# A change to a kernel

A Trainium2 kernel in Tile. Each change is traced through the code before it is run; then its result is given, and at the end why.

## The inputs

From the reference program:

~~~python
D_MODEL = 2048
BATCH = 1
SEQ = 256
DEPTH = 1
CHUNK = 64
QUERY_BLOCK = 128
SB_HEADS = 8
SB_HEAD_DIM = 128
MLA_HEADS = 8
MLA_NOPE_DIM = 128
MLA_ROPE_DIM = 64
MLA_V_DIM = 128
MLA_Q_RANK = 768
MLA_KV_RANK = 512
N_BRANCHES = 2
D_FF = -(-8 * D_MODEL // (3 * 256)) * 256
ROPE_THETA = 10000.0
NORM_EPS = 1e-6
NEG_INF = -1e30
SB_WIDTH = SB_HEADS * SB_HEAD_DIM
MLA_QK_DIM = MLA_NOPE_DIM + MLA_ROPE_DIM
IN_WIDTHS = [SB_WIDTH, SB_WIDTH, SB_WIDTH, MLA_Q_RANK, MLA_KV_RANK, MLA_ROPE_DIM, N_BRANCHES * D_MODEL]
D_IN = int(sum(IN_WIDTHS))
IN_OFFSETS = [int(o) for o in np.cumsum(IN_WIDTHS)[:-1]]
DA_HEADS = 4
DA_HD = 64
DA_W = DA_HEADS * 2 * DA_HD
SW_HEADS = 8
SW_KV = 2
SW_HD = 64
WINDOW = 128
SW_QW = SW_HEADS * SW_HD
SW_KW = SW_KV * SW_HD
MB_HEADS = 8
MB_HD = 64
MB_W = MB_HEADS * MB_HD
MB_BLOCK = 256
MB_TOPK = 3
MB_CHUNK = 32
Q_BLOCK = 128
N_BUCKETS = 32
MAX_DIST = 128
N_ATT_HEADS = DA_HEADS + SW_HEADS + MB_HEADS
N_BRANCH = 3
D_FF_2 = 5632
CONV_W = 3
def setup_inputs(seed=0):
    out = dict(first_inputs(seed))
    for name, value in second_inputs(seed + 1).items():
        if name != "x":
            out[name + "_2"] = value
    return out
def setup_inputs(seed=0):
    import zlib
    import numpy as np
    out = dict(_drawn_inputs(seed))
    spreads = {}
    factors = {'lam_q1_2': 153.881,
     'lam_k1_2': 2.769,
     'diff_subln_g_2': 18.718,
     'sinks_2': 44.238,
     'pre_mix_g_2': 3.103,
     'post_mix_g_2': 5.252,
     'pre_ffn_g_2': 4.31,
     'post_ffn_g_2': 68.028,
     'conv_b_2': 4.388,
     'lam_q2_2': 8.0,
     'lam_k2_2': 7.381}
    for name, (base, spread) in spreads.items():
        noise = np.random.default_rng([zlib.crc32(name.encode()), seed]).standard_normal(out[name].shape)
        drawn = base * np.exp(spread * noise) if base else spread * noise
        out[name] = __import__('jax').numpy.asarray(drawn.astype(out[name].dtype))
    for name, factor in factors.items():
        out[name] = (out[name] * factor).astype(out[name].dtype)
    return out
~~~

## The kernel

This version passes the check below. Parts that the changes do not touch are left out, as marked.

~~~python
import math
from contextlib import ExitStack
import numpy as np
import concourse.bass as bass
import concourse.bacc as bacc
import concourse.tile as tile
from concourse import mybir
from concourse.bass_utils import run_bass_kernel_spmd
F32 = mybir.dt.float32
F32R = mybir.dt.float32r
BF16 = mybir.dt.bfloat16
I32 = mybir.dt.int32
AF = mybir.ActivationFunctionType
OP = mybir.AluOpType
PSUM = bass.MemoryType.PSUM
P = 128
T = 256
NT = T // P
D = 2048
KD = D // P
FF = 5632
KF = FF // P
EPS = 1e-6
BIG = 1e30
LAM_INIT = 0.8 - 0.6 * math.exp(-0.3 * 0)
MAGIC = 1.5 * 2.0**23
def _two_pi():
    parts, rest = [], 2 * math.pi
    for i in range(4):
        step = 2.0 ** (-9 - 12 * i)
        c = math.floor(rest / step) * step
        parts.append(c)
        rest -= c
    return parts
TWO_PI = _two_pi()
G_BUFS = 64
PIECE = 1024
LOOK_DMA = 7
LOOK_SPLIT = 3
class Groups:
    def __init__(self):
        self.names, self.arrays, self.sizes = {}, {}, {}
    def add(self, key, w, col_groups):
        flat, where, off = [], [], 0
        k = w.shape[0] // P
        w3 = w.reshape(k, P, w.shape[1])
        for cols in col_groups:
            width = sum(b - a for a, b in cols)
            offs = []
            pk = PIECE // width
            for k0 in range(0, k, pk):
                kn = min(pk, k - k0)
                part = np.concatenate([w3[k0 : k0 + kn, :, a:b] for a, b in cols], axis=2)
                flat.append(np.ascontiguousarray(part.transpose(1, 0, 2)).reshape(-1))
                offs.append((off, k0, kn))
                off += P * kn * width
            where.append((width, offs))
        self.arrays["w_" + key] = np.concatenate(flat)
        self.sizes[key] = where
def heads(a, n, step, width, off=0):
    return [(a + i * step + off, a + i * step + off + width) for i in range(n)]
def span(a, n, w=512):
    return [[(a + i * w, a + (i + 1) * w)] for i in range(n)]
def column(v):
    return np.ascontiguousarray(v.reshape(-1, P).T)
def lay_out(x):
    g = Groups()
    w1 = x["w_in"][0]
    g.add(
        "in1",
        w1,
        [[(3072, 3584)], [(3584, 3840), (4352, 4416)], [(3840, 4352)]]
        + span(2048, 2) + span(0, 4, 256) + span(1024, 4, 256) + span(4416, 16, 256),
    )
    uq = [heads(384 * i, 2, 192, 128) for i in range(4)] + [heads(0, 8, 192, 64, 128)]
    g.add("uq", x["w_uq"][0], uq)
    ukv = [heads(h * 256, 2, 256, 128) for h in (0, 2, 4, 6)] + [heads(h * 256, 4, 256, 128, 128) for h in (0, 4)]
    g.add("ukv", x["w_ukv"][0], ukv)
    g.add("osb", x["w_o_sb"][0], span(0, 8, 256))
    g.add("omla", x["w_o_mla"][0], span(0, 8, 256))
    g.add("out1", x["w_out"][0], span(0, 4))
    both = [[(i * P, i * P + P), (FF + i * P, FF + i * P + P)] for i in range(KF)]
    g.add("gu", x["w_gate_up"][0], both)
    g.add("dn1", x["w_down"][0], span(0, 4))
    w2 = x["w_in_2"][0]
    swq = [[(1536 + h * 64, 1536 + h * 64 + 64) for i in ii for h in (i, 4 + i)] for ii in ((0, 1), (2, 3))]
    g.add(
        "in2",
        w2,
        span(0, 4, 256) + span(1024, 1) + swq + [[(2048, 2304)]]
        + span(2304, 4, 256) + span(3328, 1) + span(3840, 24, 256),
# ... lines 92 to 120 left out
    )
    a["lams"] = np.ascontiguousarray(
        np.concatenate([x["lam_q1_2"][0], x["lam_k1_2"][0], x["lam_q2_2"][0], x["lam_k2_2"][0], x["sinks_2"][0]])
    ).reshape(1, -1)
# ... lines 125 to 129 left out
def consts(a):
# ... lines 131 to 139 left out
    a["c_freq"] = np.tile(inv_freq(half)[None, :], (P, 1))
# ... lines 141 to 148 left out
def inv_freq(half):
    bits = FREQ_BITS
    assert len(bits) == half
    return np.array(bits, np.uint32).view(np.float32)
FREQ_BITS = [
# ... lines 154 to 158 left out
BUCKET_EDGES = [
# ... lines 160 to 162 left out
def rel_bucket(d):
    return np.searchsorted(np.array(BUCKET_EDGES), d, side="right") - 1
class Group:
    def __init__(self, key, idx, act, evac, kind="w", pre=None, hook=None, after=None):
        self.key, self.idx, self.act, self.evac = key, idx, act, evac
        self.kind, self.pre, self.hook, self.after = kind, pre, hook, after
        self.twin = self.of = self.ps = self.started = None
class Net:
    def __init__(self, ctx, tc, dram, sizes, colpos, out):
        self.tc, self.nc = tc, tc.nc
        self.dram, self.sizes, self.colpos, self.out = dram, sizes, colpos, out
        pool = lambda name, bufs, **k: ctx.enter_context(tc.tile_pool(name=name, bufs=bufs, **k))
# ... lines 175 to 177 left out
        self.mpool = pool("m", 4)
        self.gpool = pool("g", G_BUFS)
        self.pm = pool("pm", 4, space=PSUM)
        self.pa = pool("pa", 4, space=PSUM)
# ... lines 182 to 186 left out
    def name(self, s):
        self.n += 1
        return f"{s}_{self.n}"
    def g(self, s="g", dt=F32, shape=(P, 512)):
        return self.gpool.tile(list(shape), dt, tag="g", name=self.name(s))
    def pair(self, s):
        t = self.g(s, F32R)
        return t[:, 0:T], t[:, T : 2 * T], t
    def aux(self, s="aux"):
        return self.pa.tile([P, 512], F32, tag="aux", name=self.name(s))
    def small(self, w=2, s="st"):
        t = self.spool.tile([P, 16], F32, tag="st", name=self.name(s))
        return t[:, 0:w]
    def const(self, shape, s, dt=F32):
        return self.cpool.tile(list(shape), dt, name=s)
    def col(self, name, i):
        c = self.colpos[name] + i
        return self.colv[:, c : c + 1]
    def add_side(self, gens):
        self.queue.extend(gens)
    def step(self, width=2):
        while len(self.active) < width and self.queue:
            self.active.append(self.queue.pop(0))
        if self.active:
            gen = self.active.pop(0)
            try:
                next(gen)
                self.active.append(gen)
            except StopIteration:
                pass
    def drain_side(self):
        self.flush_tail()
        while self.active or self.queue:
            self.step()
    def add_tail(self, gen, after=None):
        self.tail.append((gen, after))
    def tail_step(self):
        old, self.tail = self.tail, []
        for gen, after in old:
            try:
                next(gen)
                self.tail.append((gen, after))
            except StopIteration:
                if after:
                    after()
    def flush_tail(self):
        while self.tail:
            self.tail_step()
    def load_piece(self, i):
# ... lines 236 to 244 left out
        raw = self.wpool.tile([P, PIECE], F32, tag="raw", name=self.name("raw"))
# ... lines 246 to 248 left out
    def load_x(self, j):
        for t in range(NT):
            c = slice(j * 512, (j + 1) * 512)
            self.nc.sync.dma_start(self.res[:, t, c], self.dram["x_nat"][:, t, c])
    def split_piece(self, i):
        raw, n, kn, width = self.raws.pop(i)
        hi = self.wpool.tile([P, PIECE], F32R, tag="hi", name=self.name("hi"))
        lo = self.wpool.tile([P, PIECE], F32R, tag="lo", name=self.name("lo"))
        self.nc.scalar.copy(hi[:, :n], raw[:, :n])
        self.nc.vector.tensor_tensor(lo[:, :n], raw[:, :n], hi[:, :n].bitcast(F32), op=OP.subtract)
        self.wts[i] = tuple(t[:, :n].rearrange("p (k c) -> p k c", k=kn) for t in (hi, lo)) + (width,)
    def load_ahead(self, i):
        while self.dma_at < min(len(self.order), i + LOOK_DMA + 1):
            self.load_piece(self.dma_at)
            self.dma_at += 1
    def split_ahead(self, i):
        while self.split_at < min(len(self.order), i + LOOK_SPLIT + 1):
            self.split_piece(self.split_at)
            self.split_at += 1
    def pieces(self, g):
        return len(self.sizes[g.key][g.idx][1])
    def run(self, groups):
# ... lines 271 to 280 left out
        slot = 0
        for i, (g, kp) in enumerate(self.order):
            self.load_ahead(i)
            if kp == 0:
                if g.pre:
                    g.pre()
                g.ps = [self.pm.tile([P, 512], F32, tag="mm", name=self.name("mm")) for _ in range(2)]
# ... lines 288 to 294 left out
                slot += 1
            if last:
                gen = g.evac(g.ps)
                if gen is not None:
                    self.add_tail(gen, g.after)
                elif g.after:
                    g.after()
            self.tail_step()
            self.step()
    def hook_of(self, g):
        return g.hook or (g.of.hook if g.of else None)
    def multiply(self, g, kp, wt, last):
        hi, lo, width = wt
        kn, ps = hi.shape[1], g.ps
        k0 = self.sizes[g.key][g.idx][1][kp][1]
        for kk in range(kn):
            xh, xl, both = g.act(k0 + kk)
            end = last and kk == kn - 1
            jobs = []
            nw = {"w": width // P, "a": 0, "m": 1}[g.kind]
            for n in range(nw):
                cs = slice(n * P, (n + 1) * P)
                jobs.append((n * 512, 2 * T, hi[:, kk, cs], both, False))
                jobs.append((n * 512 + T, T, lo[:, kk, cs], xh, end))
            cn = width - nw * P
            if cn:
                for t in range(NT):
                    ts = slice(t * P, (t + 1) * P)
                    o = t * 512 if g.kind == "a" else 512 + t * cn
                    for w, x in ((hi, xh), (lo, xh), (hi, xl)):
                        jobs.append((o, cn, x[:, ts], w[:, kk, nw * P :], end and x is xl))
            for o, on, lhs, rhs, stop in jobs:
                start = o // 512 not in g.started
                g.started.add(o // 512)
                self.nc.tensor.matmul(
                    ps[o // 512][:, o % 512 : o % 512 + on], lhsT=lhs, rhs=rhs, start=start, stop=stop, skip_group_check=True
                )
class Blocks(Net):
    def setup(self):
        nc, d = self.nc, self.dram
        self.cmat = self.const([P, 768], "cmat")
        self.colv = self.const([P, d["colv"].shape[1]], "colv")
        self.ident = self.cmat[:, 0:128]
        self.low = self.cmat[:, 128:256]
        self.neg1 = self.cmat[:, 256:384]
        self.mla_mask = self.cmat[:, 512:768]
        self.ident_bf = self.const([P, P], "ident_bf", BF16)
        self.strict_bf = self.const([P, P], "strict_bf", BF16)
        self.mhalf = self.const([P, 2], "mhalf")
        self.ones = self.const([P, 1], "ones")
        self.res = self.const([P, NT, D], "res")
        self.rbc = self.const([P, T], "rbc")
        self.rbq = self.const([P, T], "rbq")
        self.sums = self.const([P, NT, 4], "sums")
        self.pos = self.const([P, NT], "pos", I32)
        self.lams = self.const([P, 264], "lams")
        self.freq = self.g("freq")[:, 0:32]
        nc.scalar.preload_act_table_set("trig_and_small")
        nc.sync.dma_start(self.ident, d["c_mat"][:, 0:128])
        nc.scalar.dma_start(self.colv[:, 0:KD], d["colv"][:, 0:KD])
        nc.gpsimd.dma_start(self.pos, d["pos"])
        nc.gpsimd.dma_start(self.freq, d["c_freq"])
        nc.gpsimd.dma_start(self.lams, d["lams"][0:1, :].partition_broadcast(P))
        nc.vector.memset(self.mhalf, -0.5)
        nc.vector.memset(self.ones, 1.0)
    def cast_masks(self):
        self.nc.vector.tensor_copy(self.ident_bf, self.ident)
        self.nc.vector.tensor_copy(self.strict_bf, self.cmat[:, 384:512])
    def rstd(self, ss, n, w=NT):
        y, r = self.small(w), self.small(w, "r")
        self.nc.vector.tensor_scalar(y, ss, 1.0 / n, EPS, op0=OP.mult, op1=OP.add)
        self.nc.gpsimd.tensor_tensor(r, y, self.mhalf[:, 0:w], op=OP.pow)
        return r
    def sum_sq(self, src, acc):
        junk = self.g("junk")
        self.nc.scalar.activation(junk[:, 0 : src.shape[-1]], src, AF.Square, accum_out=acc)
    def stats(self, j):
        for t in range(NT):
            self.sum_sq(self.res[:, t, j * 512 : (j + 1) * 512], self.sums[:, t, j : j + 1])
    def total(self, n):
        ss = self.small()
        self.nc.vector.tensor_reduce(ss, self.sums, axis=mybir.AxisListType.X, op=OP.add)
        return self.rstd(ss, n)
    def diagonal(self, r):
        diag = self.mpool.tile([P, T], F32, tag="m", name=self.name("dg"))
        for t in range(NT):
            self.nc.vector.tensor_scalar(
                diag[:, t * P : (t + 1) * P], self.ident, r[:, t : t + 1], -1.0, op0=OP.mult, op1=OP.mult
            )
        return diag
    def broadcast_r(self, diag, qscale):
        nc = self.nc
        ps = self.aux("rb")
        nc.tensor.matmul(ps[:, 0:T], lhsT=self.neg1, rhs=diag, start=True, stop=True)
        nc.scalar.copy(self.rbc, ps[:, 0:T])
        if qscale is not None:
            nc.vector.tensor_scalar(self.rbq, ps[:, 0:T], qscale, None, op0=OP.mult)
    def split_act(self, dst, src, scale=None):
        nc = self.nc
        hi, lo = dst[0:2]
        if scale is None:
            nc.scalar.copy(hi, src)
            nc.vector.tensor_tensor(lo, src, hi.bitcast(F32), op=OP.subtract)
        else:
            nc.scalar.activation(hi, src, AF.Copy, scale=scale)
            nc.vector.scalar_tensor_tensor(lo, src, scale, hi.bitcast(F32), op0=OP.mult, op1=OP.subtract)
    def normed_tile(self, k, gname):
        ps = self.aux("tr")
        for t in range(NT):
            self.nc.tensor.transpose(ps[:, t * P : (t + 1) * P], self.res[:, t, k * P : (k + 1) * P], self.ident)
        u = self.pair("u")
        self.split_act(u, ps[:, 0:T], self.col(gname, k))
        return u
    def load_rows(self, i):
        self.gain = [self.g("gain") for _ in range(4)]
        for j in range(4):
            src = self.dram["rows"][i : i + 1, j * 512 : (j + 1) * 512].partition_broadcast(P)
            self.nc.gpsimd.dma_start(self.gain[j], src)
    def post_evac(self, j):
        def f(ps):
            tiles = [self.g("mg") for _ in range(NT)]
            for t in range(NT):
                self.sum_sq(ps[t], self.sums[:, t, j : j + 1])
                v = 1 - t
                self.nc.vector.tensor_tensor(tiles[v], ps[v], self.gain[j], op=OP.mult)
            self.gain[j] = None
            self.mg[j] = tiles
        return f
    def residual(self, j, r, t, half=None, dve=True):
        h = self.res[:, t, j * 512 : (j + 1) * 512]
        m = self.mg[j][t]
        if half is not None:
            h, m = (x[:, half * 256 : half * 256 + 256] for x in (h, m))
        if dve:
            self.nc.vector.scalar_tensor_tensor(h, m, r[:, t : t + 1], h, op0=OP.mult, op1=OP.add)
        else:
            self.nc.scalar.activation(m, m, AF.Copy, scale=r[:, t : t + 1])
            self.nc.gpsimd.tensor_tensor(h, h, m, op=OP.add)
    def renorm(self, first, gname, qscale, update=True, twin=None):
        self.u = [None] * KD
        if twin:
            first.twin, twin.of = twin, first
        units = {0: 1, 1: 2, 3: 3} if twin else {0: 1, 2: 2, 4: 3}
        sums = {1: 0, 3: 1, 4: 2, 5: 3}
        def unit(q):
            if update and q == 0:
                for half in range(2):
                    for t in range(NT):
                        self.residual(q, self.rpost, t, half)
            for k in range(4 * q, 4 * q + 4):
                self.u[k] = self.normed_tile(k, gname)
        def pre():
            self.r_ready = False
            if update:
                self.rpost = self.total(D)
            unit(0)
            ready(1)
        def ready(q):
            if update and q < 4:
                self.residual(q, self.rpost, 1, dve=False)
                self.residual(q, self.rpost, 0)
        def late():
            for q in range(4):
                self.stats(q)
                yield
            self.rpre = self.total(D)
            yield from broadcast()
        def broadcast():
            diag = self.diagonal(self.rpre)
            yield
            self.broadcast_r(diag, qscale)
            self.r_ready = True
        def hook(p):
            if p in units:
                unit(units[p])
                ready(units[p] + 1)
            if p == 5 and twin:
                self.add_tail(late())
            if not twin:
                if p in sums:
                    self.stats(sums[p])
                if p == 6:
                    self.rpre = self.total(D)
                if p == 7:
                    self.add_tail(broadcast())
        first.pre, first.hook = pre, hook
    def put_o(self, ps, name, scale=None):
        o = self.pair(name)
        self.split_act(o, ps[:, 0:T], scale)
        return o
    def stick_head(self, h):
        nc = self.nc
        q, k = self.sq[h], self.sk[h]
        v = [self.sv[h // 4][t][:, (h % 4) * P : (h % 4) * P + P] for t in range(NT)]
        z = self.aux("z")
        nc.tensor.matmul(z[:, 0:T], lhsT=k[:, 0:P], rhs=q, start=True, stop=False, skip_group_check=True)
        nc.tensor.matmul(z[:, T:384], lhsT=k[:, P:T], rhs=q[:, P:T], start=False, stop=False, skip_group_check=True)
        for c in (0, T):
            nc.tensor.matmul(z[:, c : c + P], lhsT=self.ident_bf, rhs=self.strict_bf, start=False, stop=False, skip_group_check=True)
        zz = z[:, 0:384]
        a = self.g("a")[:, 0:384]
        nc.scalar.activation(a, zz, AF.Abs)
        nc.scalar.activation(a, a, AF.Exp, scale=-1.0)
        nc.scalar.activation(a, a, AF.Ln, bias=self.ones)
        sp = self.g("sp")[:, 0:384]
        nc.vector.scalar_tensor_tensor(sp, zz, 0.0, a, op0=OP.max, op1=OP.add)
        yield
        nc.tensor.matmul(zz, lhsT=self.low, rhs=sp, start=False, stop=False, skip_group_check=True)
        nc.tensor.matmul(z[:, P:T], lhsT=self.neg1, rhs=sp[:, T:384], start=False, stop=True, skip_group_check=True)
        w = self.g("w")[:, 0:384]
        nc.scalar.activation(w, zz, AF.Exp)
        yield
        self.o_sb[h] = self.put_o(self.weigh(v, w), "osb")
    def weigh(self, v, w, ps=None, rows=slice(0, P)):
        nc = self.nc
        ps = self.aux("o") if ps is None else ps
        nc.tensor.matmul(ps[rows, 0:T], lhsT=v[0], rhs=w[:, 0:T], start=True, stop=False, skip_group_check=True)
        nc.tensor.matmul(ps[rows, P:T], lhsT=v[1], rhs=w[:, T:384], start=False, stop=True, skip_group_check=True)
        return ps
    def scores(self, parts, mask, floor=None):
        nc = self.nc
        s = self.aux("s")
        for c, w, qs, start in ((0, T, slice(P, T), True), (T, P, slice(0, P), False)):
            for i, (q, k) in enumerate(parts):
                nc.tensor.matmul(
                    s[:, c : c + w], lhsT=q[:, qs], rhs=k[:, 0:w], start=start and i == 0,
                    stop=i == len(parts) - 1, skip_group_check=True,
                )
        e = self.g("e")
        mn = self.small()
        for i, (c, w) in enumerate(((0, T), (T, P))):
# ... lines 526 to 528 left out
            )
        if floor is not None:
            nc.vector.tensor_scalar(mn, mn, floor, None, op0=OP.min)
        sm = self.small()
# ... lines 533 to 537 left out
    def divide(self, e, c):
        for i, (a, w) in enumerate(((0, T), (T, P))):
            self.nc.vector.tensor_scalar(e[:, a : a + w], e[:, a : a + w], c[:, i : i + 1], None, op0=OP.mult)
    def turn(self, e):
        nc = self.nc
        ps = self.aux("pt")
        for dst, src in ((0, 2), (1, 0), (2, 1)):
            nc.tensor.transpose(ps[:, dst * P : (dst + 1) * P], e[:, src * P : (src + 1) * P], self.ident)
        pt = self.g("pt")[:, 0:384]
        nc.vector.tensor_copy(pt, ps[:, 0:384])
        return pt
    def inverse(self, sm):
        c = self.small()
        self.nc.vector.reciprocal(c, sm)
        return c
    def mla_head(self, h):
        b = slice(64 * (h % 2), 64 * (h % 2) + 64)
        parts = [(self.mq[h], self.mk[h]), (self.mqr[h // 2][b], self.kr[b])]
        e, _, sm = self.scores(parts, self.mla_mask)
        self.divide(e, self.inverse(sm))
        yield
        w = self.turn(e)
        yield
        v = [self.mv[h // 4][t][:, (h % 4) * P : (h % 4) * P + P] for t in range(NT)]
        self.o_mla[h] = self.put_o(self.weigh(v, w), "omla")
    def bias_tile(self, h):
        m = self.mpool.tile([P, T], F32, tag="m", name=self.name("m"))
        src = bass.AP(self.bias.tensor, self.bias.offset + h * P * 384 + 127, [[383, P], [1, T]])
        self.nc.gpsimd.dma_start(m, src)
        return m
    def diff_head(self, h):
# ... lines 569 to 589 left out
        v = [self.dv[t][:, h * P : (h + 1) * P] for t in range(NT)]
        ps = self.aux("on")
        for j, (lhs, val, start) in enumerate(((w[:, 0:P], v[0], True), (w[:, P:T], v[0], False), (w[:, T:384], v[1], False))):
            c = P * min(j, 1)
            nc.tensor.matmul(ps[:, c : c + P], lhsT=lhs, rhs=val, start=start, stop=j != 1, skip_group_check=True)
        ss = self.small()
        for t in range(NT):
            self.sum_sq(ps[:, t * P : (t + 1) * P], ss[:, t : t + 1])
        r = self.rstd(ss, P)
        on = self.g("on")
        for t in range(NT):
            nc.vector.tensor_scalar(on[:, t * P : (t + 1) * P], ps[:, t * P : (t + 1) * P], r[:, t : t + 1], None, op0=OP.mult)
        yield
        po = self.aux("ot")
        for t in range(NT):
            nc.tensor.transpose(po[:, t * P : (t + 1) * P], on[:, t * P : (t + 1) * P], self.ident)
        self.o_a[h] = self.put_o(po, "oa", self.subg)
    def soft_pair(self, qs, ks, masks, vs, out, i, name, floors=None, sinks=None):
# ... lines 608 to 622 left out
        for j in range(2):
            ws.append(self.turn(es[j]))
            yield
        ps = self.aux("o")
        for j in range(2):
            self.weigh(vs[j], ws[j], ps, slice(64 * j, 64 * j + 64))
        out[i] = self.put_o(ps, name)
    def evac_rows(self, store, i, scale=None):
        def f(ps):
            tiles = []
            for t in range(NT):
                o = self.g("nat")
                if scale is None:
                    self.nc.scalar.copy(o, ps[t])
                else:
                    self.nc.scalar.activation(o, ps[t], AF.Copy, scale=self.rpre[:, t : t + 1])
                tiles.append(o)
            store[i] = tiles
        return f
    def gather(self, ps, name, scale=None, n=2):
        nc = self.nc
        low, o = self.g("low"), self.g(name)
        for i in range(n):
            c = slice(i * T, (i + 1) * T)
            a, b = ps[i][:, 0:T], ps[i][:, T : 2 * T]
            if scale is None:
                nc.scalar.copy(low[:, c], b)
                nc.vector.tensor_tensor(o[:, c], a, low[:, c], op=OP.add)
            else:
                nc.scalar.mul(low[:, c], b, scale)
                nc.vector.scalar_tensor_tensor(o[:, c], a, scale, low[:, c], op0=OP.mult, op1=OP.add)
        return o
    def scale_r(self, o, rb, n=2):
        o3 = o[:, 0 : n * T].rearrange("p (n t) -> p n t", n=n)
        self.nc.gpsimd.tensor_tensor(o3, o3, rb[:, None, :].to_broadcast([P, n, T]), op=OP.mult)
    def gathered(self, ps, name, rb, n=2):
        o = self.gather(ps, name, n=n)
        yield
        while not self.r_ready:
            yield
        self.scale_r(o, rb, n)
        return o
    def evac_cols(self, store, i, mult):
        def f(ps):
            if mult is None or isinstance(mult, float):
                o = self.gather(ps, "tr", mult)
            else:
                o = yield from self.gathered(ps, "tr", mult)
            for n in range(2):
                store[2 * i + n] = o[:, n * T : (n + 1) * T]
            store["pair", i] = o
        return f
    def rope_tables(self):
        nc = self.nc
        posf = self.const([P, NT], "posf")
        for _ in range(10):
            yield
        nc.vector.tensor_copy(posf, self.pos)
        self.cast_masks()
        self.trig = self.const([P, 2, NT * 32], "trig")
        r, n, nh = (self.g("rp")[:, 0 : NT * 32] for _ in range(3))
        for t in range(NT):
            nc.vector.tensor_scalar(r[:, t * 32 : (t + 1) * 32], self.freq, posf[:, t : t + 1], None, op0=OP.mult)
        def rounded(dst, src, scale):
            nc.vector.tensor_scalar(dst, src, scale, MAGIC, op0=OP.mult, op1=OP.add)
            nc.vector.tensor_scalar(dst, dst, MAGIC, None, op0=OP.subtract)
        def take(m, c):
            nc.vector.scalar_tensor_tensor(r, m, -c, r, op0=OP.mult, op1=OP.add)
        rounded(n, r, 1.0 / (2 * math.pi))
        rounded(nh, n, 1.0 / 2048)
        nc.vector.scalar_tensor_tensor(n, nh, -2048.0, n, op0=OP.mult, op1=OP.add)
        for c in TWO_PI:
            take(nh, 2048.0 * c)
            take(n, c)
        rounded(n, r, 1.0 / (2 * math.pi))
        for c in TWO_PI[:3]:
            take(n, c)
        lim = 3.1415925
        nc.vector.tensor_scalar(r, r, -lim, lim, op0=OP.max, op1=OP.min)
        a = self.g("rp")[:, 0 : NT * 32]
        half = self.const([P, 1], "halfpi")
        nc.vector.memset(half, math.pi / 2)
        nc.scalar.activation(self.trig[:, 0], r, AF.Sin)
        nc.scalar.activation(a, r, AF.Abs)
        nc.scalar.activation(self.trig[:, 1], a, AF.Sin, bias=half, scale=-1.0)
    def rotate(self, dst, src, t, n):
        nc = self.nc
        a, b = (self.g("ro")[:, 0 : n * 64].rearrange("p (h x j) -> p h x j", h=n, x=2) for _ in range(2))
        for o, which in ((a, 1), (b, 0)):
            f = self.trig[:, which, t * 32 : (t + 1) * 32][:, None, None, :].to_broadcast([P, n, 2, 32])
            nc.vector.tensor_tensor(o, src, f, op=OP.mult)
        nc.vector.tensor_tensor(dst[:, :, 0], a[:, :, 0], b[:, :, 1], op=OP.subtract)
        nc.vector.tensor_tensor(dst[:, :, 1], a[:, :, 1], b[:, :, 0], op=OP.add)
    def latents(self):
        nc = self.nc
        qa, qb, kv = self.lat["qa"], self.lat["qb"], self.lat["kv"]
        ss = self.small(2 * NT + NT)
        for t in range(NT):
            self.sum_sq(qa[t], ss[:, t : t + 1])
            self.sum_sq(qb[t][:, 0:256], ss[:, NT + t : NT + t + 1])
            self.sum_sq(kv[t], ss[:, 2 * NT + t : 2 * NT + t + 1])
        nc.vector.tensor_tensor(ss[:, 0:NT], ss[:, 0:NT], ss[:, NT : 2 * NT], op=OP.add)
        rq, rk = self.rstd(ss[:, 0:NT], 768), self.rstd(ss[:, 2 * NT :], 512)
        kr = self.g("kr")
        for t in range(NT):
            for src, r in ((qa[t], rq), (qb[t][:, 0:256], rq), (kv[t], rk)):
                nc.vector.tensor_scalar(src, src, r[:, t : t + 1], None, op0=OP.mult)
            for c in range(2):
                dst = kr[:, t * P + 64 * c : t * P + 64 * c + 64].rearrange("p (h x j) -> p h x j", h=1, x=2)
                self.rotate(dst, qb[t][:, 256:320].rearrange("p (h x j) -> p h x j", h=1, x=2), t, 1)
        for _ in range(4):
            yield
        cols = [(qa, c, "qn", c) for c in range(4)] + [(qb, c, "qn", 4 + c) for c in range(2)]
        cols += [(kv, c, "kvn", c) for c in range(4)]
        self.ql, self.kl = [], []
        for i, (src, c, gname, k) in enumerate(cols):
            ps = self.aux("lt")
            for t in range(NT):
                nc.tensor.transpose(ps[:, t * P : (t + 1) * P], src[t][:, c * P : (c + 1) * P], self.ident)
            u = self.pair("lat")
            self.split_act(u, ps[:, 0:T], self.col(gname, k))
            (self.ql if gname == "qn" else self.kl).append(u)
            if i % 2:
                yield
        ps = self.aux("lt")
        for t in range(NT):
            nc.tensor.transpose(ps[:, t * P : (t + 1) * P], kr[:, t * P : (t + 1) * P], self.ident)
        self.kr = self.const([P, T], "krt")
        nc.scalar.copy(self.kr, ps[:, 0:T])
    def evac_qb(self, ps):
        tiles = []
        for t in range(NT):
            o = self.g("qb")
            self.nc.scalar.activation(o[:, 0:320], ps[t][:, 0:320], AF.Copy, scale=self.rpre[:, t : t + 1])
            tiles.append(o)
        self.lat["qb"] = tiles
    def evac_qrope(self, ps):
        self.qrot = []
        for t in range(NT):
            o = self.g("qrot")
            form = lambda x: x.rearrange("p (h x j) -> p h x j", h=8, x=2)
            self.rotate(form(o), form(ps[t]), t, 8)
            self.qrot.append(o)
    def turn_qrope(self):
        for i in range(4):
            if i % 2 == 0:
                o = self.g("qrt")
                ps = self.aux("qt")
            c = (i % 2) * T
            for t in range(NT):
                self.nc.tensor.transpose(ps[:, c + t * P : c + (t + 1) * P], self.qrot[t][:, i * P : (i + 1) * P], self.ident)
            self.mqr[i] = o[:, c : c + T]
            if i % 2:
                self.nc.scalar.mul(o, ps, -(192.0 ** -0.5))
                yield
    def split_pair(self, src, store, i):
        hi, lo = self.g("hh", F32R), self.g("hl", F32R)
        self.split_act((hi, lo), src)
        for n in range(2):
            c = slice(n * T, (n + 1) * T)
            store[2 * i + n] = (hi[:, c], lo[:, c], None)
    def sigmoids(self, gates, bname, n):
        for p in range(n):
            while ("pair", p) not in gates:
                yield
            for i in (2 * p, 2 * p + 1):
                self.nc.scalar.activation(gates[i], gates[i], AF.Sigmoid, bias=self.col(bname, i))
            if p % 2:
                yield
    def branch_evac(self, b, j, nb, gates):
        nc = self.nc
        def evac(ps):
# ... lines 795 to 797 left out
            yield
            nc.gpsimd.tensor_tensor(g, g, y, op=OP.mult)
            if not b:
                return
            yield
            nc.gpsimd.tensor_tensor(g, g, gates["pair", p - 8], op=OP.add)
            if b < nb - 1:
                return
# ... lines 806 to 808 left out
    def swiglu_evac(self, i):
        nc = self.nc
        def f(ps):
            o = yield from self.gathered(ps, "gu", self.rbc)
            yield
            g, u = o[:, 0:T], o[:, T : 2 * T]
            nc.scalar.activation(g, g, AF.Silu)
            yield
            nc.gpsimd.tensor_tensor(g, g, u, op=OP.mult)
            yield
            self.h[i] = self.pair("h")
            self.split_act(self.h[i], g)
        return f
    def conv_evac(self, i):
        nc = self.nc
        def f(ps):
# ... lines 825 to 838 left out
            nc.scalar.activation(g, g, AF.Gelu_apprx_tanh)
            yield
            nc.gpsimd.tensor_tensor(g, g, v, op=OP.mult)
            yield
            self.h[i] = self.pair("h")
            self.split_act(self.h[i], g)
        return f
    def ffn(self, key_up, key_dn, evac, gname, row):
        self.h = [None] * KF
        ups = [Group(key_up, i, lambda k: self.u[k], evac(i)) for i in range(KF)]
        self.renorm(ups[0], gname, None, twin=ups[1])
        dns = [Group(key_dn, j, lambda k: self.h[k], self.post_evac(j), "a") for j in range(4)]
        dns[0].pre = lambda: self.load_rows(row)
        return ups + dns
    def mix_out(self, branches, gates, key_out, row):
        self.mix = [None] * KD
        gs = []
        for j in range(8):
            for b, (key, o) in enumerate(branches):
                gs.append(Group(key, j, lambda k, o=o: o[k], self.branch_evac(b, j, len(branches), gates)))
        outs = [Group(key_out, j, lambda k: self.mix[k], self.post_evac(j), "a") for j in range(4)]
        outs[0].pre = lambda: self.load_rows(row)
        return gs, outs
    def block1(self):
        nc = self.nc
        u = lambda k: self.u[k]
        self.lat, self.sv, self.mv = {}, {}, {}
        self.sq, self.sk, self.mq, self.mk, self.mqr = {}, {}, {}, {}, {}
        gates = {}
        self.o_sb, self.o_mla = [None] * 8, [None] * 8
        gs = [
            Group("in1", 0, u, self.evac_rows(self.lat, "qa", 1), "a"),
            Group("in1", 1, u, self.evac_qb, "a"),
            Group("in1", 2, u, self.evac_rows(self.lat, "kv", 1), "a", after=lambda: self.add_side([self.latents()])),
        ]
        self.renorm(gs[0], "pre1", P ** -0.5, update=False)
        gs += [Group("in1", 3 + i, u, self.evac_rows(self.sv, i, 1), "a") for i in range(2)]
        gs += [Group("in1", 5 + i, u, self.evac_cols(self.sq, i, self.rbq)) for i in range(4)]
        gs += [Group("in1", 9 + i, u, self.evac_cols(self.sk, i, self.rbc)) for i in range(4)]
        def stick():
            self.drain_side()
            nc.scalar.preload_act_table_set("natural_log_exp_and_others")
            self.add_side([self.stick_head(h) for h in range(8)])
        ql, kl = (lambda k: self.ql[k]), (lambda k: self.kl[k])
        gs += [Group("uq", i, ql, self.evac_cols(self.mq, i, -(192.0 ** -0.5))) for i in range(4)]
        gs[-4].pre = stick
        gs += [Group("uq", 4, ql, self.evac_qrope, "a", after=lambda: self.add_side([self.turn_qrope()]))]
        gs += [Group("ukv", i, kl, self.evac_cols(self.mk, i, None)) for i in range(4)]
        gs += [Group("ukv", 4 + i, kl, self.evac_rows(self.mv, i), "a") for i in range(2)]
        heads = [self.mla_head(h) for h in range(8)]
        gs[-1].after = lambda: self.add_side(heads + [self.sigmoids(gates, "bg1", 16)])
        gs += [Group("in1", 13 + i, u, self.evac_cols(gates, i, self.rbc)) for i in range(16)]
        mixes, outs = self.mix_out([("osb", self.o_sb), ("omla", self.o_mla)], gates, "out1", 0)
        mixes[0].pre = self.drain_side
        ffn = self.ffn("gu", "dn1", self.swiglu_evac, "ffn1", 1)
        ffn[1].after = lambda: self.add_side([self.bias_rows()])
        return gs + mixes + outs + ffn
    def bias_rows(self):
        nc, d = self.nc, self.dram
        tab, hot, mask = self.g("tab"), self.g("hot"), self.g("bm")
        nc.gpsimd.dma_start(tab[:, 0:P], d["tab"])
        nc.gpsimd.dma_start(hot[:, 0:384], d["c_hot"])
        nc.gpsimd.dma_start(mask[:, 0:384], d["c_bmask"])
        yield
        yield
        ps = self.aux("bias")
        nc.tensor.matmul(ps[:, 0:384], lhsT=tab[:, 0:P], rhs=hot[:, 0:384], start=True, stop=True)
        nc.vector.tensor_tensor(mask[:, 0:384], ps[:, 0:384], mask[:, 0:384], op=OP.add)
        self.bias = self.tc.dram_tile([20, P, 384], F32, name="bias")
        nc.gpsimd.dma_start(self.bias, mask[0:20, None, 0:384].to_broadcast([20, P, 384]))
    def scalars(self):
        nc = self.nc
        lams = self.lams
        s = self.const([P, 4], "lam")
        junk = self.g("junk")
        for i in range(2):
            nc.vector.scalar_tensor_tensor(
                junk[:, 0:64], lams[:, i * 128 : i * 128 + 64], 1.0, lams[:, i * 128 + 64 : i * 128 + 128],
                op0=OP.mult, op1=OP.mult, accum_out=s[:, i : i + 1],
            )
        nc.scalar.activation(s[:, 0:2], s[:, 0:2], AF.Exp)
        nc.vector.tensor_tensor(s[:, 2:3], s[:, 1:2], s[:, 0:1], op=OP.subtract)
        nc.vector.tensor_scalar(s[:, 2:3], s[:, 2:3], LAM_INIT, None, op0=OP.subtract)
        nc.vector.tensor_scalar(s[:, 3:4], self.col("sub", 0), 1.0 - LAM_INIT, None, op0=OP.mult)
        self.nlam, self.subg = s[:, 2:3], s[:, 3:4]
        self.sinks = self.const([P, 2, 8], "sinks")
        nc.vector.tensor_copy(self.sinks[:, 0], lams[:, 256:264])
        nc.vector.tensor_scalar(self.sinks[:, 1], lams[:, 256:264], -1.0, None, op0=OP.mult)
    def evac_sw(self, ps):
        o = self.g("sv")
        for t in range(NT):
            self.nc.scalar.activation(
                o[:, t * P : (t + 1) * P], ps[1][:, t * P : (t + 1) * P], AF.Copy, scale=self.rpre[:, t : t + 1]
            )
        self.swv = [o[:, t * P : (t + 1) * P] for t in range(NT)]
        k = yield from self.gathered(ps, "sk", self.rbc, n=1)
        self.swk = k[:, 0:T]
    def block2(self):
        nc = self.nc
        u = lambda k: self.u[k]
        dq, dk, dv, bq, bk, bv, sq = {}, {}, {}, {}, {}, {}, {}
        self.o_a, self.o_b, self.o_c = [None] * 4, [None] * 4, [None] * 4
        gates = {}
        def diffs():
            self.dq, self.dk, self.dv = dq, dk, dv[0]
            self.scalars()
            self.add_side([self.diff_head(h) for h in range(4)])
        def windows():
            gens = []
            for i in range(4):
                vs = [[self.swv[t][:, 64 * j : 64 * j + 64] for t in range(NT)] for j in range(2)]
                hs = (i, 4 + i)
                gens.append(
                    self.soft_pair(
                        sq[i], self.swk, [4 + h for h in hs], vs, self.o_b, i, "ob",
                        floors=[self.sinks[:, 1, h : h + 1] for h in hs], sinks=[self.sinks[:, 0, h : h + 1] for h in hs],
                    )
                )
            self.add_side(gens)
        def mobas():
            gens = []
            for i in range(4):
                hs = (2 * i, 2 * i + 1)
                vs = [[bv[0][t][:, 64 * h : 64 * h + 64] for t in range(NT)] for h in hs]
                gens.append(self.soft_pair(bq[i], bk[i], [12 + h for h in hs], vs, self.o_c, i, "oc"))
            self.add_side(gens + [self.sigmoids(gates, "bg2", 24)])
        gs = [
            Group("in2", 0, u, self.evac_cols(dq, 0, self.rbq)),
            Group("in2", 1, u, self.evac_cols(dq, 1, self.rbq)),
            Group("in2", 2, u, self.evac_cols(dk, 0, self.rbc)),
            Group("in2", 3, u, self.evac_cols(dk, 1, self.rbc)),
            Group("in2", 4, u, self.evac_rows(dv, 0, 1), "a", after=diffs),
            Group("in2", 5, u, self.evac_cols(sq, 0, self.rbq)),
            Group("in2", 6, u, self.evac_cols(sq, 1, self.rbq)),
            Group("in2", 7, u, self.evac_sw, "m", after=windows),
            Group("in2", 8, u, self.evac_cols(bq, 0, self.rbq)),
            Group("in2", 9, u, self.evac_cols(bq, 1, self.rbq)),
            Group("in2", 10, u, self.evac_cols(bk, 0, self.rbc)),
            Group("in2", 11, u, self.evac_cols(bk, 1, self.rbc)),
            Group("in2", 12, u, self.evac_rows(bv, 0, 1), "a", after=mobas),
        ]
        self.renorm(gs[0], "pre2", -0.125, twin=gs[1])
        gs += [Group("in2", 13 + i, u, self.evac_cols(gates, i, self.rbc)) for i in range(24)]
        mixes, outs = self.mix_out([("oa", self.o_a), ("ob", self.o_b), ("oc", self.o_c)], gates, "out2", 2)
        mixes[0].pre = self.drain_side
        return gs + mixes + outs + self.ffn("up", "dn2", self.conv_evac, "ffn2", 3)
    def finish(self):
        r = self.total(D)
        for j in range(4):
            for t in range(NT):
                self.residual(j, r, t, dve=t == 0 or j == 3)
                c = slice(j * 512, (j + 1) * 512)
                self.nc.sync.dma_start(self.out[t * P : (t + 1) * P, c], self.res[:, t, c])
    def build(self):
        self.setup()
        self.add_side([self.rope_tables()])
        groups = self.block1() + self.block2()
        groups[-1].after = self.finish
        self.run(groups)
def kernel(**inputs):
    arrays, sizes, colpos = lay_out({k: np.asarray(v) for k, v in inputs.items()})
    nc = bacc.Bacc("TRN2", target_bir_lowering=False, num_devices=1)
    dram = {
        n: nc.dram_tensor(n, a.shape, mybir.dt.from_np(a.dtype), kind="ExternalInput").ap() for n, a in arrays.items()
    }
    out = nc.dram_tensor("out", (T, D), F32, kind="ExternalOutput").ap()
    with tile.TileContext(nc) as tc, ExitStack() as ctx:
        ctx.enter_context(tc.manual_schedule())
        Blocks(ctx, tc, dram, sizes, colpos, out).build()
    r = run_bass_kernel_spmd(nc, [arrays], core_ids=[0])
    return r.results[0]["out"].reshape(1, T, D)
~~~

## The check

Each version is built for the chip and then run in the instruction-level simulator with its race detector on. The run must end, and the outputs must be finite and agree with the reference within bounds. A version can fail by a data race, a semaphore race, a deadlock, NaN or inf, wrong values, a read of memory that it has not written, or a refusal by the build. The simulator fills memory that was never written with NaN and refuses most reads of bytes that still belong to an earlier tile. Tile gives a tile its slot at its first write; tiles of one tag take their slots in the order in which the code first writes them, while other ready work may be reordered; a deadlock over slots is found when the kernel is built.

## Change 1, to the kernel above

~~~diff
--- before.py
+++ after.py
@@ -33,7 +33,7 @@
         rest -= c
     return parts
 TWO_PI = _two_pi()
-G_BUFS = 64
+G_BUFS = 57
 PIECE = 1024
 LOOK_DMA = 7
 LOOK_SPLIT = 3
@@ -347,19 +347,25 @@
         self.rbq = self.const([P, T], "rbq")
         self.sums = self.const([P, NT, 4], "sums")
         self.pos = self.const([P, NT], "pos", I32)
-        self.lams = self.const([P, 264], "lams")
         self.freq = self.g("freq")[:, 0:32]
         nc.scalar.preload_act_table_set("trig_and_small")
         nc.sync.dma_start(self.ident, d["c_mat"][:, 0:128])
         nc.scalar.dma_start(self.colv[:, 0:KD], d["colv"][:, 0:KD])
         nc.gpsimd.dma_start(self.pos, d["pos"])
         nc.gpsimd.dma_start(self.freq, d["c_freq"])
-        nc.gpsimd.dma_start(self.lams, d["lams"][0:1, :].partition_broadcast(P))
         nc.vector.memset(self.mhalf, -0.5)
         nc.vector.memset(self.ones, 1.0)
+        self.idle = self.const([P, P], "idle", BF16)
+        nc.vector.memset(self.idle, 0.0)
+        self.warm(8)
     def cast_masks(self):
         self.nc.vector.tensor_copy(self.ident_bf, self.ident)
         self.nc.vector.tensor_copy(self.strict_bf, self.cmat[:, 384:512])
+    def warm(self, n):
+        ps = self.aux("warm")
+        rhs = self.idle[:, None, :].to_broadcast([P, 4, P])
+        for _ in range(n):
+            self.nc.tensor.matmul(ps.rearrange("p (a b) -> p a b", a=4), lhsT=self.idle, rhs=rhs, start=True, stop=True)
     def rstd(self, ss, n, w=NT):
         y, r = self.small(w), self.small(w, "r")
         self.nc.vector.tensor_scalar(y, ss, 1.0 / n, EPS, op0=OP.mult, op1=OP.add)
@@ -446,8 +452,11 @@
         def pre():
             self.r_ready = False
             if update:
+                self.warm(12)
                 self.rpost = self.total(D)
             unit(0)
+            if not update:
+                self.warm(4)
             ready(1)
         def ready(q):
             if update and q < 4:
@@ -688,12 +697,16 @@
             nc.vector.tensor_scalar(dst, dst, MAGIC, None, op0=OP.subtract)
         def take(m, c):
             nc.vector.scalar_tensor_tensor(r, m, -c, r, op0=OP.mult, op1=OP.add)
+        yield
         rounded(n, r, 1.0 / (2 * math.pi))
         rounded(nh, n, 1.0 / 2048)
         nc.vector.scalar_tensor_tensor(n, nh, -2048.0, n, op0=OP.mult, op1=OP.add)
         for c in TWO_PI:
             take(nh, 2048.0 * c)
             take(n, c)
+            if c == TWO_PI[1]:
+                yield
+        yield
         rounded(n, r, 1.0 / (2 * math.pi))
         for c in TWO_PI[:3]:
             take(n, c)
@@ -720,17 +733,21 @@
         for t in range(NT):
             self.sum_sq(qa[t], ss[:, t : t + 1])
             self.sum_sq(qb[t][:, 0:256], ss[:, NT + t : NT + t + 1])
+        yield
+        for t in range(NT):
             self.sum_sq(kv[t], ss[:, 2 * NT + t : 2 * NT + t + 1])
         nc.vector.tensor_tensor(ss[:, 0:NT], ss[:, 0:NT], ss[:, NT : 2 * NT], op=OP.add)
         rq, rk = self.rstd(ss[:, 0:NT], 768), self.rstd(ss[:, 2 * NT :], 512)
         kr = self.g("kr")
         for t in range(NT):
+            yield
             for src, r in ((qa[t], rq), (qb[t][:, 0:256], rq), (kv[t], rk)):
                 nc.vector.tensor_scalar(src, src, r[:, t : t + 1], None, op0=OP.mult)
+            yield
             for c in range(2):
                 dst = kr[:, t * P + 64 * c : t * P + 64 * c + 64].rearrange("p (h x j) -> p h x j", h=1, x=2)
                 self.rotate(dst, qb[t][:, 256:320].rearrange("p (h x j) -> p h x j", h=1, x=2), t, 1)
-        for _ in range(4):
+        for _ in range(2):
             yield
         cols = [(qa, c, "qn", c) for c in range(4)] + [(qb, c, "qn", 4 + c) for c in range(2)]
         cols += [(kv, c, "kvn", c) for c in range(4)]
@@ -891,11 +908,13 @@
         mixes, outs = self.mix_out([("osb", self.o_sb), ("omla", self.o_mla)], gates, "out1", 0)
         mixes[0].pre = self.drain_side
         ffn = self.ffn("gu", "dn1", self.swiglu_evac, "ffn1", 1)
-        ffn[1].after = lambda: self.add_side([self.bias_rows()])
+        ffn[-2].after = lambda: self.add_side([self.bias_rows()])
         return gs + mixes + outs + ffn
     def bias_rows(self):
         nc, d = self.nc, self.dram
         tab, hot, mask = self.g("tab"), self.g("hot"), self.g("bm")
+        self.lams = self.g("lams")[:, 0:264]
+        nc.gpsimd.dma_start(self.lams, d["lams"][0:1, :].partition_broadcast(P))
         nc.gpsimd.dma_start(tab[:, 0:P], d["tab"])
         nc.gpsimd.dma_start(hot[:, 0:384], d["c_hot"])
         nc.gpsimd.dma_start(mask[:, 0:384], d["c_bmask"])
~~~

### Trace

1. The hunks, in order.
   - `G_BUFS` goes from 64 to 57. This is the slot count of tag `g`, whose tiles are [128, 512] in 4-byte types, 2 KiB per partition each.
   - `setup` drops the constant `lams` and its load. It adds `idle`, [128, 128] BF16, a memset and `warm(8)`.
   - `warm(n)` is new: n matmuls into one `aux` PSUM tile (pool `pa`, 4 slots).
   - `renorm.pre` calls `warm(12)` when `update`, else `warm(4)` after `unit(0)`.
   - `rope_tables` gets three more yields.
   - `latents` gets five yields and its loop of 4 yields becomes 2.
   - `bias_rows` is queued after `ffn[-2]` rather than `ffn[1]`, and now makes `lams` a `g` tile and loads it.

2. Operands of `warm`. `lhsT=self.idle` is [128, 128] BF16. The moving operand is [128, 4, 128], 512 columns, and the output is 512 fp32, which is 2 KiB or one bank. The Trainium skill allows 512 moving columns and one bank per matmul. `nc.vector.memset(self.idle, 0.0)` writes all of `idle` before `self.warm(8)` reads it. Every matmul has `start=True`, so it clears the bank's bits and overwrites. No one reads the tile. Could leftover bits harm the slot's next user? Other `aux` users begin with a `start=True` matmul or a transpose, which clears the same bank's bits. The tile's accesses are all on TensorE and its slot is released after them. This closes.

3. Are the trig tables still written before `rotate` reads them? `rope_tables` is queued first: ten yields, then the new three, so `trig` is written by about the fourteenth step. In1 groups 0, 1 and 2 have widths 512, 320 and 512, so `pk` is 2, 3 and 2 by division: 1024 // 320 = 3, giving 6 pieces, and 8 pieces for each 512 group. That is 22 pieces, one `step` each. `latents` is queued only after the 22nd, so `trig` comes first. `posf` and the masks remain before the new yields. `stick_head` starts after `drain_side`. Closed.

4. `latents` across its yields. `ss` is a [128, 16] tile; the q sums are written before the first yield, the kv sums after it, and the combined add and both `rstd` calls follow all of them. `ql` and `kl` are first used by `uq` and `ukv`; `gs[-4].pre = stick` calls `drain_side`, which finishes `latents`. Closed.

5. Is `lams` set before `scalars` reads it? `ffn` returns `ups + dns`, 44 + 4, so `ffn[-2]` is `dns[2]`. `post_evac`'s `f` returns None, so its `after` runs at once. `dns[3]` then has 44 / 2 = 22 pieces, each with one `step`, and `bias_rows` needs three. `scalars` runs in `diffs`, after in2 group 4. The DMA covers columns 0 to 263 and all reads lie within them. `self.bias` is likewise set before `diff_head`. Closed on order; the tile takes one `g` slot for that span.

6. The slot count. Which phase of tag `g` is fullest? In the first `ffn`, `self.u` is 16 tiles, since `pair` makes one `g` tile per k and `KD` is 16. `self.h` is 44 tiles of one slot each, all read by every `dns` group, so none is released during the ups. Each up group reads `self.u[k]` for all k, so every u tile lives until group 43 reads it. Question: can 57 slots carry groups 40 to 43?

7. Timing of the tail. A gu group is 256 wide, so `pk` is 4 and it has four pieces. `swiglu_evac(i)` is put on the tail at piece 3 of group i, and `tail_step` runs in the same trip.
   - (i, 3): `gather` writes `low` and then `gu`, yields.
   - (i+1, 0): `scale_r`, yields. (i+1, 1): Silu. (i+1, 2): multiply.
   - (i+1, 3): `self.h[i] = self.pair("h")` and `split_act`.
   In trip (i+1, 3) the older generator goes first, so the order of first writes is h[i], `low` of i+1, `gu` of i+1.

8. First trips: at (1, 3), h[0] is written with 16 u tiles, and `mg` leftovers are dying; far from 57. Middle, trip (21, 3): 16 u + h[0..19] + gu20 = 37, and h[20] makes 38. No trouble.

9. Last trips. Before the write of h[40] in trip (41, 3):
   - u: 16, all still to be read by groups 42 and 43;
   - h[0..39]: 40;
   - gu40: 1, which `split_act(self.h[40], g)` still reads.
   The total is 57, every slot. h[40] needs a 58th. gu40 is freed only after `split_act` has written both halves of h[40], so it cannot make the room. No h can go before the `dns` groups.

10. Can u tiles be freed some other way? The earliest release is u[0..3], after piece 0 of group 43. Group 43 takes two `mm` tiles; `pm` has 4 slots, two per group, so 43 needs the pair of group 41 while 42 holds the other. Group 41's PSUM is read by `nc.scalar.copy(low[:, c], b)` and the vector add into `gu41`. Those tiles are first written after h[40], in the tag's order, so they wait behind it. Even apart from that, they need u 16 + h[0..40] 41 + low + gu = 59. The cycle is: h[40] waits for a u slot, the u slot waits for group 43, group 43 waits for group 41's PSUM, and that waits for `low` behind h[40].

11. Against the earlier constant: with 64 slots the need up to the release of u is 59 or 60 (trip (42, 3): u 16, h[0..41] 42, `low`, gu42), which fits. So the count agrees with the passing code. The order list in `run` is partly left out; the printed `twin` links tie only `ups[0]` and `ups[1]`, so the last groups rest on the printed loop. `conv_evac` is partly left out, and the second ffn is not needed for the finding.

12. Weighing. The `warm` matmuls, the yields and the moved `lams` load close. The reduced `G_BUFS` leaves h[40] without a slot on every schedule, because slots are given at first write in code order. The forecast is a slot deadlock, found at the build of the first `ffn`.

Verdict before the run: it deadlocks (chance of passing: 6 in 100).

### Result

The version deadlocked.

~~~text
DeadlockException: Deadlock detected!
Tile gu_1898_10221 (needed by I-10223, InstTensorTensor from kernel.py::659) is waiting for a slot of tag 'g' of pool 'g' (bufs=57); all of that tag's slots are held by h_1259_6391, h_1260_6394, h_1267_6443, h_1284_6545, h_1301_6647, h_1318_6749, h_1335_6851, h_1352_6953, h_1369_7055, h_1386_7157, h_1403_7259, h_1420_7361, h_1437_7463, h_1454_7565, h_1471_7667, h_1488_7769, h_1505_7871, h_1522_7973, h_1539_8075, h_1556_8177, h_1573_8279, h_1590_8381, h_1607_8483, h_1624_8585, h_1641_8687, h_1658_8789, h_1675_8891, h_1692_8993, h_1709_9095, h_1726_9197, h_1743_9299, h_1760_9401, h_1777_9503, h_ [cut]
Tile raw_1899_10226 (needed by I-10227, InstDMACopy from kernel.py::247) is waiting for a slot of tag 'raw' of pool 'w' (bufs=4); all of that tag's slots are held by raw_1882_10124, raw_1887_10149, raw_1890_10172, raw_1893_10195.
If the tiles on a line above must be live at the same time, raise bufs= for their tag or give some of them another tag.
  line 1024, in kernel: with tile.TileContext(nc) as tc, ExitStack() as ctx:
~~~

## Trying a fix

Step 9 found this shortage; bufs=57 meets it one write earlier. The h numbers rise by 17 a group, so gu_1898 is group 40's: 16 u, h[0..39] and its `low` hold all 57 (the list is cut). Step 11's 60 is the floor; 64 also served the partly hidden `conv_evac`.

~~~diff
--- before.py
+++ after.py
@@ -34,5 +34,5 @@
     return parts
 TWO_PI = _two_pi()
-G_BUFS = 57
+G_BUFS = 64
 PIECE = 1024
 LOOK_DMA = 7
~~~

In trip (42, 3) the first ffn needs 16 + 42 + 2 = 60 slots, and 64 hold them. Space is safe: the passing kernel had 64 slots and the 1056-byte `lams`, where `idle` now takes 256 bytes. During `dns[3]`, 44 h, 6 `mg`, 1 `gain` and 4 `bias_rows` tiles make 55. The remaining risk is a second fault in block 2, which the failed build never reached, such as the slot that `lams` now holds until `scalars`. Chance of passing: 92 in 100.

The patched version passed the check.

The passing run confirms that 64 slots suffice, `conv_evac` and block 2 included. It does not show that 60 would, and the patched version was not run on a chip. "Step 11's 60 is the floor" is not supported: 60 is the peak when no tile waits. With 59 slots only gu42 would lack one, and on the printed lines it could wait for a u tile, since group 43 needs the PSUM pair of group 41, which has been read by then. With 58, gu41 would lack a slot and that pair would stay held. Part of `run` is left out, and neither count was run. The patch cures the fault and gives up only the smaller `G_BUFS`. A separate tag for `h` would be another place, untested. "The h numbers rise by 17 a group": true only from `h_1267` on; the first two are adjacent.

## Why change 1 failed

The rule, from the message and the text of the check: a tag has `bufs` slots, given at first write in code order, so a tile that finds all of them held by tiles with reads still to come waits. Where those reads lie behind the wait, the build stops. Before the change, 64 slots stood above the peak of 60 that comes before any u tile is released.

On a chip. The build stops while the instructions are being ordered, so no program exists and nothing reaches a chip.

The trace in hindsight. The forecast was right; steps 6 and 9 decided it, by counting 16 u tiles plus the accumulated h tiles against 57. The first blocked tile is misplaced.

Step 9, "h[40] needs a 58th": gu40 is already the 58th in trip (40, 3), and never gets a slot.

Step 10, "group 43 waits for group 41's PSUM": the stall comes earlier.

Step 12, "leaves h[40] without a slot": the message names a `gu` tile.

Step 8, "at (1, 3), h[0] is written": the names of h[0] and h[1] are adjacent, so both were likely drawn in one later trip.

Step 11, "59 or 60": its own sum is 60. The patched version passed with 64.

To carry over. When a change lowers the slot count of a shared tag, sum the tiles that stay live through the longest accumulating phase, plus every temporary held at once during one evacuation (here `low` and `gu` together), and compare this peak with the new count. A count at or above the peak is enough for that phase. Below it a tile waits, and the build deadlocks only if the releases it waits for depend on work behind that wait.
